# Operand layout of the keys for the hi/lo split score matmuls in the banded attention (groups 0, 1 and the sink branch)

A Trainium2 kernel in Tile, reviewed for correctness before it was run.

## The reference

~~~python
import jax, jax.numpy as jnp
from jax import lax
import numpy as np
D_MODEL = 1024
BATCH = 1
SEQ = 1024
DEPTH = 1
DEC_BATCH = 8
DEC_SEQ = 1
PAST_LEN = 2048
PAGE_SIZE = 128
HEAD_DIM = 64
A_WINDOWS = (128, 512, 2048)
A_DILATIONS = (1, 4, 16)
A_GROUPS = 3
A_HEADS = 8
A_WIDTH = A_HEADS * HEAD_DIM
B_WINDOW = 128
B_HEADS = 8
B_KV_HEADS = 2
B_WIDTH = B_HEADS * HEAD_DIM
B_KV_WIDTH = B_KV_HEADS * HEAD_DIM
BLOCK = 128
NORM_EPS = 1e-6
ALIBI_MAX_EXP = 8.0
IN_SPLITS = (A_WIDTH,) * (3 * A_GROUPS) + (B_WIDTH, B_KV_WIDTH, B_KV_WIDTH, A_WIDTH, B_WIDTH, D_MODEL, D_MODEL)
IN_WIDTH = sum(IN_SPLITS)
SPLIT_POINTS = tuple(int(c) for c in np.cumsum(IN_SPLITS)[:-1])
kernel_name = "dilated_swa_gated_hybrid_step"
def rms_norm(x, gain):
    xf = x.astype(jnp.float32)
    y = xf * lax.rsqrt(jnp.mean(xf * xf, axis=-1, keepdims=True) + NORM_EPS)
    return (y * gain.astype(jnp.float32)).astype(x.dtype)
def alibi_slopes(n_heads, dilation):
    expo = -ALIBI_MAX_EXP * np.arange(1, n_heads + 1, dtype=np.float32) / n_heads
    return (np.exp2(expo) / dilation).astype(np.float32)
def project_inputs(x, norm_gain, w_in, qk_norm_a, qk_norm_b):
    n, t = x.shape[:2]
    h = rms_norm(x, norm_gain)
    parts = jnp.split(jnp.einsum("ntd,de->nte", h, w_in), SPLIT_POINTS, axis=-1)
    heads = lambda a: a.reshape(n, t, -1, HEAD_DIM)
    a_qkv = [(rms_norm(heads(parts[3 * g]), qk_norm_a[g, 0]),
              rms_norm(heads(parts[3 * g + 1]), qk_norm_a[g, 1]),
              heads(parts[3 * g + 2])) for g in range(A_GROUPS)]
    i = 3 * A_GROUPS
    b_qkv = (rms_norm(heads(parts[i]), qk_norm_b[0]),
             rms_norm(heads(parts[i + 1]), qk_norm_b[1]),
             heads(parts[i + 2]))
    gates = tuple(parts[i + 3:])
    return a_qkv, b_qkv, gates
def masked_softmax(s, valid, sink):
    s = jnp.where(valid, s, -jnp.inf)
    lse = jax.nn.logsumexp(s, axis=-1)
    if sink is not None:
        lse = jnp.logaddexp(lse, sink)
    return jnp.exp(s - lse[..., None]), lse
def banded_attention(q, k, v, slopes, sinks, max_delta, dist):
    n, length, n_heads, hd = q.shape
    kh = k.shape[2]
    rep = n_heads // kh
    nb = -(-length // BLOCK)
    pad = nb * BLOCK - length
    blocks = lambda a: jnp.pad(a, ((0, 0), (0, pad), (0, 0), (0, 0))).reshape(n, nb, BLOCK, a.shape[2], hd)
    shift = lambda a: jnp.pad(a, ((0, 0), (1, 0), (0, 0), (0, 0), (0, 0)))[:, :-1]
    qb = blocks(q).reshape(n, nb, BLOCK, kh, rep, hd)
    kb, vb = blocks(k), blocks(v)
    kk = jnp.concatenate([shift(kb), kb], axis=2)
    vv = jnp.concatenate([shift(vb), vb], axis=2)
    s = jnp.einsum("nbqgrd,nbkgd->nbgrqk", qb, kk).astype(jnp.float32) * (hd ** -0.5)
    delta = np.arange(BLOCK)[:, None] + BLOCK - np.arange(2 * BLOCK)[None, :]
    k_abs = np.arange(nb)[:, None] * BLOCK - BLOCK + np.arange(2 * BLOCK)[None, :]
    valid = (delta >= 0)[None] & (delta <= max_delta)[None] & (k_abs[:, None, :] >= 0)
    bias = -jnp.asarray(slopes).reshape(kh, rep)[:, :, None, None] * (delta * dist).astype(np.float32)
    sink = None if sinks is None else sinks.astype(jnp.float32).reshape(kh, rep)[:, :, None]
    p, lse = masked_softmax(s + bias, valid[:, None, None], sink)
    o = jnp.einsum("nbgrqk,nbkgd->nbqgrd", p.astype(v.dtype), vv)
    o = o.reshape(n, nb * BLOCK, n_heads, hd)[:, :length]
    lse = lse.transpose(0, 1, 4, 2, 3).reshape(n, nb * BLOCK, n_heads)[:, :length]
    return o, lse
def dilated_prompt(q, k, v, window, dil):
    n, s_len = q.shape[:2]
    stride = lambda a: a.reshape(n, s_len // dil, dil, *a.shape[2:]).swapaxes(1, 2).reshape(n * dil, s_len // dil, *a.shape[2:])
    unstride = lambda a: a.reshape(n, dil, s_len // dil, *a.shape[2:]).swapaxes(1, 2).reshape(n, s_len, *a.shape[2:])
    o, lse = banded_attention(stride(q), stride(k), stride(v), alibi_slopes(A_HEADS, dil), None, window // dil, dil)
    return unstride(o), unstride(lse)
def decode_attention(q, cache_kv, k_new, v_new, n_keys, dil, slopes, sinks, window):
    n, t_new, n_heads, hd = q.shape
    kh = k_new.shape[2]
    rep = n_heads // kh
    buf_len = cache_kv.shape[1]
    kk = jnp.concatenate([cache_kv[:, :, 0].astype(k_new.dtype), k_new], axis=1)
    vv = jnp.concatenate([cache_kv[:, :, 1].astype(v_new.dtype), v_new], axis=1)
    steps = np.arange(n_keys)
    idx = buf_len + np.arange(t_new)[:, None] - steps[None, :] * dil
    valid = idx >= 0
    idx = np.maximum(idx, 0)
    kg, vg = kk[:, idx], vv[:, idx]
    s = jnp.einsum("ntgrd,ntkgd->ntgrk", q.reshape(n, t_new, kh, rep, hd), kg).astype(jnp.float32) * (hd ** -0.5)
    bias = -jnp.asarray(slopes).reshape(kh, rep)[:, :, None] * (steps * dil).astype(np.float32)
    sink = None if sinks is None else sinks.astype(jnp.float32).reshape(kh, rep)
    p, lse = masked_softmax(s + bias, valid[:, None, None, :], sink)
    o = jnp.einsum("ntgrk,ntkgd->ntgrd", p.astype(vv.dtype), vg).reshape(n, t_new, n_heads, hd)
    keep = min(window, buf_len + t_new)
    new_kv = jnp.stack([kk[:, -keep:], vv[:, -keep:]], axis=2)
    return o, lse.reshape(n, t_new, n_heads), new_kv
def merge_branches(x, o_a_groups, lse_a, o_b, gates, w_branch_a, w_branch_b, w_out):
    n, t = x.shape[:2]
    z_a, z_b, g_a, g_b = gates
    wts = jax.nn.softmax(lse_a, axis=0)
    o_a = jnp.einsum("gnth,gnthd->nthd", wts.astype(o_a_groups.dtype), o_a_groups)
    a = o_a.reshape(n, t, A_WIDTH) * jax.nn.silu(z_a)
    b = o_b.reshape(n, t, B_WIDTH) * jax.nn.silu(z_b)
    mixed = jax.nn.sigmoid(g_a) * jnp.einsum("nte,ed->ntd", a, w_branch_a) \
        + jax.nn.sigmoid(g_b) * jnp.einsum("nte,ed->ntd", b, w_branch_b)
    return x + jnp.einsum("ntd,de->nte", mixed, w_out)
def layer_prompt(x, norm_gain, w_in, qk_norm_a, qk_norm_b, b_sinks, w_branch_a, w_branch_b, w_out):
    a_qkv, (bq, bk, bv), gates = project_inputs(x, norm_gain, w_in, qk_norm_a, qk_norm_b)
    s_len = x.shape[1]
    o_list, lse_list, new_a = [], [], []
    for g in range(A_GROUPS):
        q, k, v = a_qkv[g]
        o, lse = dilated_prompt(q, k, v, A_WINDOWS[g], A_DILATIONS[g])
        o_list.append(o)
        lse_list.append(lse)
        keep = min(A_WINDOWS[g], s_len)
        new_a.append(jnp.stack([k[:, s_len - keep:], v[:, s_len - keep:]], axis=2))
    o_b, _ = banded_attention(bq, bk, bv, alibi_slopes(B_HEADS, 1), b_sinks, B_WINDOW, 1)
    keep = min(B_WINDOW, s_len)
    new_b = jnp.stack([bk[:, s_len - keep:], bv[:, s_len - keep:]], axis=2)
    y = merge_branches(x, jnp.stack(o_list), jnp.stack(lse_list), o_b, gates, w_branch_a, w_branch_b, w_out)
    return y, new_a, new_b
def layer_sample(x, caches_a, cache_b, norm_gain, w_in, qk_norm_a, qk_norm_b, b_sinks, w_branch_a, w_branch_b, w_out):
    a_qkv, (bq, bk, bv), gates = project_inputs(x, norm_gain, w_in, qk_norm_a, qk_norm_b)
    o_list, lse_list, new_a = [], [], []
    for g in range(A_GROUPS):
        q, k, v = a_qkv[g]
        dil = A_DILATIONS[g]
        o, lse, kv = decode_attention(q, caches_a[g], k, v, A_WINDOWS[g] // dil + 1, dil,
                                      alibi_slopes(A_HEADS, dil), None, A_WINDOWS[g])
        o_list.append(o)
        lse_list.append(lse)
        new_a.append(kv)
    o_b, _, new_b = decode_attention(bq, cache_b, bk, bv, B_WINDOW + 1, 1, alibi_slopes(B_HEADS, 1), b_sinks, B_WINDOW)
    y = merge_branches(x, jnp.stack(o_list), jnp.stack(lse_list), o_b, gates, w_branch_a, w_branch_b, w_out)
    return y, new_a, new_b
def setup_inputs(seed: int = 0) -> dict:
    key = jax.random.key(seed)
    ks = jax.random.split(key, 16)
    nrm = lambda k, shape: jax.random.normal(k, shape, dtype=jnp.float32)
    return {
        "x_prompt": nrm(ks[0], (BATCH, SEQ, D_MODEL)),
        "x_sample": nrm(ks[1], (DEC_BATCH, DEC_SEQ, D_MODEL)),
        "cache_a1_kv": nrm(ks[2], (DEPTH, DEC_BATCH, min(A_WINDOWS[0], PAST_LEN), 2, A_HEADS, HEAD_DIM)),
        "cache_a2_kv": nrm(ks[3], (DEPTH, DEC_BATCH, min(A_WINDOWS[1], PAST_LEN), 2, A_HEADS, HEAD_DIM)),
        "cache_a3_kv": nrm(ks[4], (DEPTH, DEC_BATCH, min(A_WINDOWS[2], PAST_LEN), 2, A_HEADS, HEAD_DIM)),
        "cache_b_kv": nrm(ks[5], (DEPTH, DEC_BATCH, min(B_WINDOW, PAST_LEN), 2, B_KV_HEADS, HEAD_DIM)),
        "norm_gain": 1.0 + 0.02 * nrm(ks[6], (DEPTH, D_MODEL)),
        "w_in": nrm(ks[7], (DEPTH, D_MODEL, IN_WIDTH)) * D_MODEL ** -0.5,
        "qk_norm_a": 1.0 + 0.02 * nrm(ks[8], (DEPTH, A_GROUPS, 2, HEAD_DIM)),
        "qk_norm_b": 1.0 + 0.02 * nrm(ks[9], (DEPTH, 2, HEAD_DIM)),
        "b_sinks": nrm(ks[10], (DEPTH, B_HEADS)),
        "w_branch_a": nrm(ks[11], (DEPTH, A_WIDTH, D_MODEL)) * A_WIDTH ** -0.5,
        "w_branch_b": nrm(ks[12], (DEPTH, B_WIDTH, D_MODEL)) * B_WIDTH ** -0.5,
        "w_out": nrm(ks[13], (DEPTH, D_MODEL, D_MODEL)) * D_MODEL ** -0.5,
    }
def reference(x_prompt, x_sample, cache_a1_kv, cache_a2_kv, cache_a3_kv, cache_b_kv, norm_gain, w_in,
              qk_norm_a, qk_norm_b, b_sinks, w_branch_a, w_branch_b, w_out):
    caches_a = (cache_a1_kv, cache_a2_kv, cache_a3_kv)
    y_prompt, y_sample = x_prompt, x_sample
    pa = [[] for _ in range(A_GROUPS)]
    sa = [[] for _ in range(A_GROUPS)]
    pb, sb = [], []
    for layer in range(DEPTH):
        params = (norm_gain[layer], w_in[layer], qk_norm_a[layer], qk_norm_b[layer], b_sinks[layer],
                  w_branch_a[layer], w_branch_b[layer], w_out[layer])
        y_prompt, new_pa, new_pb = layer_prompt(y_prompt, *params)
        y_sample, new_sa, new_sb = layer_sample(y_sample, [c[layer] for c in caches_a], cache_b_kv[layer], *params)
        for g in range(A_GROUPS):
            pa[g].append(new_pa[g])
            sa[g].append(new_sa[g])
        pb.append(new_pb)
        sb.append(new_sb)
    new_a1_prompt, new_a2_prompt, new_a3_prompt = [jnp.stack(r) for r in pa]
    new_a1_sample, new_a2_sample, new_a3_sample = [jnp.stack(r) for r in sa]
    new_b_prompt = jnp.stack(pb)
    new_b_sample = jnp.stack(sb)
    return (y_prompt, y_sample, new_a1_prompt, new_a2_prompt, new_a3_prompt, new_b_prompt,
            new_a1_sample, new_a2_sample, new_a3_sample, new_b_sample)
_drawn_inputs = setup_inputs
def setup_inputs(seed=0):
    import zlib
    import numpy as np
    out = dict(_drawn_inputs(seed))
    spreads = {}
    factors = {'norm_gain': 2.73, 'qk_norm_a': 3.826, 'qk_norm_b': 3.532, 'b_sinks': 2.669}
    for name, (base, spread) in spreads.items():
        noise = np.random.default_rng([zlib.crc32(name.encode()), seed]).standard_normal(out[name].shape)
        drawn = base * np.exp(spread * noise) if base else spread * noise
        out[name] = __import__('jax').numpy.asarray(drawn.astype(out[name].dtype))
    for name, factor in factors.items():
        out[name] = (out[name] * factor).astype(out[name].dtype)
    return out
~~~

## The kernel before

This version passed the check below.

Parts that the change does not touch are left out, as marked.

~~~python
from contextlib import ExitStack
import numpy as np
import concourse.bass as bass
import concourse.tile as tile
from concourse import mybir
from concourse._compat import with_exitstack
from concourse.masks import make_identity
F32 = mybir.dt.float32
F32R = mybir.dt.float32r
BF16 = mybir.dt.bfloat16
AF = mybir.ActivationFunctionType
ALU = mybir.AluOpType
AX = mybir.AxisListType
PSUM = bass.MemoryType.PSUM
DRAM = bass.MemoryType.DRAM
D = 1024
T = 1024
NB = 8
TT = T + NB
KK = D // 128
CH = 344
NCH = 3
WIN = (128, 512, 2048)
DIL = (1, 4, 16)
KEEP = (128, 512, 1024)
EPS = 1e-6
NEG = -1e30
NT_IN = 66
NT_ALL = 82
def tile_order():
    g = [(k, 0, d) for d in range(8) for k in ("ga", "gb")]
    def gates(n):
        return [g.pop(0) for _ in range(n)]
    GB, GA = (2, 1, 2, 1), ((0, 1, 1), (0, 0, 1), (0, 0, 1), (0, 0, 1))
    o = gates(4) + [("k", 3, 0), ("v", 3, 0), ("q", 3, 0)]
# ... lines 36 to 48 left out
ORDER = tile_order()
# ... lines 50 to 52 left out
def hybrid_step(ctx: ExitStack, tc: tile.TileContext, a):
    nc = tc.nc
    ctx.enter_context(tc.manual_schedule())
    def pool(name, **kw):
        return ctx.enter_context(tc.tile_pool(name=name, bufs=1, **kw))
# ... lines 58 to 62 left out
    def psum(tag, bufs, dt=F32, name=None):
        return ps.tile([128, 512], dt, tag=tag, bufs=bufs, name=name or "ps_" + tag)
    ident = cst.tile([128, 128], F32, name="ident")
    make_identity(nc, ident)
    blk = cst.tile([128, 128], F32R, name="blk")
    gain = cst.tile([128, KK], F32, name="gain")
    qkg = cst.tile([128, 8], F32, name="qkg")
    eps = cst.tile([128, 1], F32, name="eps")
    sel = cst.tile([128, 8], F32, name="sel")
    selT = cst.tile([8, 128], F32, name="selT")
    dbias = cst.tile([128, 8, 8], F32, name="dbias")
    dcol = cst.tile([128, 40], F32, name="dcol")
    kcol = cst.tile([128, 8], F32, name="kcol")
    hsel = cst.tile([128, 2], F32, name="hsel")
    nsink = cst.tile([128, 8], F32, name="nsink")
# ... lines 78 to 80 left out
    hi = hp.tile([128, KK, TT], F32R, name="h_hi")
    lo = hp.tile([128, KK, TT], F32R, name="h_lo")
    o_dr = dr.tile([8, 128, TT], F32, name="o_dr")
    st_dr = dr.tile([4, 3, T, 4], F32, name="st_dr")
    g_dr = {(k, d): dr.tile([128, TT], F32, name=f"{k}{d}_dr") for k in ("ga", "gb") for d in range(8)}
    sc_dr = dr.tile([8, 3, 2, T], F32, name="sc_dr")
    W = {}
    stage = {}
    def w_load(n, s=None, ks=slice(0, KK)):
        if n < NT_ALL:
            if n not in stage:
                stage[n] = wp.tile([128, KK, 128], F32, tag="ws", bufs=1, name="w_st") if s is None else s
            nc.sync.dma_start(stage[n][:, ks], a["w"][n][:, ks])
    def w_conv(n, pair=None, ks=slice(0, KK), eng=nc.gpsimd):
        if n < NT_ALL:
            if n not in W:
                W[n] = pair or [wp.tile([128, KK, 128], F32R, tag=t, bufs=2, name="w") for t in ("wh", "wl")]
            s = stage[n][:, ks]
            wh, wl = [w[:, ks] for w in W[n]]
            nc.scalar.activation(wh, s, AF.Copy)
            eng.tensor_tensor(wl, s, wh.bitcast(F32), op=ALU.subtract)
    def cache_copies():
        for g in (2, 1, 0):
            L = WIN[g]
            src, dst = a[f"ca{g}"], a[f"sa{g}"]
            step = 256
            for b in range(NB):
                for r in range(0, L - 1, step):
                    m = min(step, L - 1 - r) * 1024
                    o = b * L + r
                    sides = [bass.AP(tensor=t.tensor, offset=t.offset + x * 1024, ap=[[m // 16, 16], [m // 32, 2], [1, m // 32]])
                             for t, x in ((dst, o), (src, o + 1))]
                    nc.sync.dma_start(*sides)
# ... lines 114 to 120 left out
    def rt(name):
        return bp.tile([128, TT], F32R, tag="B", bufs=18, name=name)
    def ft(name):
        return bp.tile([128, TT], F32, tag="B", bufs=18, name=name)
    ap2 = tc.alloc_tile_pool(name="att", bufs=1, reuse_waits="tile")
    def tmp(tag, shape, dt=F32, bufs=1):
        return ap2.tile(shape, dt, tag=tag, bufs=bufs, name=tag)
    xs = [ft(f"x{k}") for k in range(KK)]
    def cols(j):
        return slice(j * CH, (j + 1) * CH)
    def x_load(j, ks=range(KK)):
        for k in ks:
# ... lines 133 to 137 left out
    roots = [root[:, :CH], tmp("rn", [128, CH], bufs=2), tmp("rn", [128, CH], bufs=2)]
    sq = [room(ft("xsq"), 3) + room(ft("xsq"), 3) + room(root, 2, CH), room(cf, 2, 256)]
    for _ in range(2):
        sq[1] += room(tmp("dkv", [128, 8, 128], bufs=2).rearrange("p k e -> p (k e)"), 2)
    sq[1] += room(tmp("sc", [128, 3, 256], bufs=2).rearrange("p g c -> p (g c)"), 2)
    def sv(j, k):
        return sq[min(j, 1)][k]
    def h_raw(j, k):
        x, c = xs[k][:, cols(j)], cols(j)
        nc.scalar.activation(hi[:, k, c], x, AF.Copy, scale=gain[:, k:k + 1])
        nc.vector.scalar_tensor_tensor(lo[:, k, c], x, gain[:, k:k + 1], hi[:, k, c].bitcast(F32), op0=ALU.mult, op1=ALU.subtract)
    def h_square(j, k):
        nc.scalar.activation(sv(j, k), xs[k][:, cols(j)], AF.Square)
# ... lines 151 to 155 left out
    def h_root(j):
        pm = psum("w", 4)
        nc.tensor.matmul(pm[:, :CH], ones, sv(j, 0), start=True, stop=True)
        t = tmp("sq", [128, CH])
        rsqrt_act(roots[j], t, pm[:, :CH], D)
        rsqrt_dve(roots[j], t, pm[:, :CH], D)
    late = []
    def h_scale(j, k):
        c = cols(j)
        x = xs[k][:, c]
        nc.vector.scalar_tensor_tensor(x, x, gain[:, k:k + 1], roots[j], op0=ALU.mult, op1=ALU.mult)
        nc.scalar.activation(hi[:, k, c], x, AF.Copy)
        late.append(k)
        while late and (late[0] < k or k == KK - 1):
            i = late.pop(0)
            eng = nc.vector if i % 4 == 1 else nc.gpsimd
            eng.tensor_tensor(lo[:, i, c], xs[i][:, c], hi[:, i, c].bitcast(F32), op=ALU.subtract)
    def rsqrt_act(r, t, ssq, n):
        nc.scalar.activation(r, ssq, AF.Ln, scale=1.0 / n, bias=eps)
# ... lines 175 to 179 left out
    def dense_ops(pt, n, ch, ks, src):
        wh, wl = W[n]
        s_hi, s_lo = src
        c = slice(ch * CH, (ch + 1) * CH)
        ops = []
        for k, sk in ks:
            ops += [(wh[:, k], s_hi(sk)[:, c]), (wh[:, k], s_lo(sk)[:, c]), (wl[:, k], s_hi(sk)[:, c])]
        N = len(ops)
        def one(i):
            nc.tensor.matmul(pt[:, :CH], ops[i][0], ops[i][1], start=(i == 0), stop=(i == N - 1))
        return [lambda i=i: one(i) for i in range(N)]
    later, early = {}, {}
    now = [0]
    gens = {"dec": [], "mer": []}
    def after(parts, f, first=False):
        (early if first else later).setdefault(now[0] + parts, []).append(f)
    def spawn(lane, g, parts=1):
        after(parts, lambda: gens[lane].append([g, 0]))
    def step_gen(lane):
        if gens[lane]:
            e = gens[lane][0]
            if e[1] > 0:
                e[1] -= 1
                return
            try:
                e[1] = (next(e[0]) or 1) - 1
            except StopIteration:
                gens[lane].pop(0)
    def run_early():
        for f in early.pop(now[0], ()):
            f()
    def part_end(in_att):
        run_early()
        if in_att:
            att_part(now[0] % 3)
        while now[0] in later:
            for f in later.pop(now[0]):
                f()
        if in_att:
            step_gen("dec")
            step_gen("mer")
        now[0] += 1
    jobs = []
    class Job:
        pass
    def prep_q(j, h):
        if h == 0:
            j.sq = []
        t = rt("q_st")
        j.sq.append(t)
        s = slice(64 * h, 64 * h + 64)
        r = slice(64 - 64 * h, 128 - 64 * h)
        v = j.view(j.q[s, :T])
        nc.scalar.activation(j.view_o(t[s, :T]), v, AF.Copy)
        nc.gpsimd.tensor_tensor(j.view_o(t[r, :T]), v, j.view_o(t[s, :T]).bitcast(F32), op=ALU.subtract)
    def side(t):
        return t[:, :T].rearrange("p (b l k) -> p b l k", l=2, k=128)
    def prep_k2(j, y):
        v = j.k[:, :T].rearrange("p (s r) -> p r s", r=16)[:, 8 * y:8 * y + 8].rearrange("p (b w) s -> p b w s", w=2)
        if y == 0:
            j.sk = [[rt("k_st") for _ in range(2)] for _ in range(2)]
        for h in range(2):
            s = slice(64 * h, 64 * h + 64)
            r = slice(64 - 64 * h, 128 - 64 * h)
            t = side(j.sk[h][y])
            t4 = t.rearrange("p b l (w s) -> p b l w s", s=64)
            nc.gpsimd.memset(t[r, :, 0].bitcast(F32), 0.0)
            nc.scalar.activation(t4[s, :, 0], v[s], AF.Copy)
            nc.vector.tensor_tensor(t4[s, :, 1], v[s], t4[s, :, 0].bitcast(F32), op=ALU.subtract)
            nc.sync.dma_start(t[r, :, 1].bitcast(F32), t[s, :, 0].bitcast(F32))
    def prep_k(j):
        j.kh = rt("k_hi")
        nc.scalar.activation(j.view_o(j.kh[:, :T]), j.view(j.k[:, :T]), AF.Copy)
    def prep_kl(j):
        j.sk = [rt("k_st0"), rt("k_st1")]
        for h in range(2):
            s = slice(64 * h, 64 * h + 64)
            r = slice(64 - 64 * h, 128 - 64 * h)
            nc.vector.tensor_tensor(j.view_o(j.sk[h][s, :T]), j.view(j.k[s, :T]), j.view_o(j.kh[s, :T]).bitcast(F32), op=ALU.subtract)
            nc.sync.dma_start(j.sk[h][r, :T].bitcast(F32), j.kh[s, :T].bitcast(F32))
    def prep_v(j, half):
        if half == 0:
            j.vv = []
        j.vv.append(rt("v"))
        pt = psum("w", 4)
        for i in range(4):
            nc.tensor.transpose(pt[:, 128 * i:128 * i + 128], j.keys(j.v, 4 * half + i), ident)
        def split():
            pv = pt.rearrange("p (x e) -> p x e", e=64)
            o = j.vv[half][:, :T].rearrange("p (x l e) -> p x l e", l=2, e=64)
            nc.scalar.activation(o[:, :, 0], pv, AF.Copy)
            nc.vector.tensor_tensor(o[:, :, 1], pv, o[:, :, 0].bitcast(F32), op=ALU.subtract)
        after(1, split, True)
    def unit_blocks(g, i):
        if g == 2:
            return [(4 * i + b, 4 * i + b, 1) for b in range(4)]
        out = []
        for b in (2 * i, 2 * i + 1):
            first = b == 0 if g in (0, 3) else b % 2 == 0
            out.append((b, b, 1) if first else (b, b - 1, 2))
        return out
    class Unit:
        pass
    def make_units(j):
        us = []
        for h in range(2):
            for i in range(2 if j.g == 2 else 4):
                u = Unit()
                u.j, u.h, u.i = j, h, i
                u.blocks = unit_blocks(j.g, i)
                u.n = 128 * sum(b[2] for b in u.blocks)
                u.last = h == 1 and i == (1 if j.g == 2 else 3)
                us.append(u)
        return us
    def stage_s(u):
        j, h = u.j, u.h
        hd = heads(j.g, j.c)[h]
        s = slice(64 * h, 64 * h + 64)
        u.p = tmp("P", [128, 512], bufs=3)
        if j.g == 2:
            bias = tab3[:, hd]
            for x in range(2):
                pt = psum("w", 4)
                pv = pt.rearrange("p (b l k) -> p b l k", l=2, k=128)
                for y in range(2):
                    b = 2 * x + y
                    qb = 4 * u.i + b
                    nc.tensor.matmul(pt[:, 256 * y:256 * y + 256], j.sq[h][:, 128 * qb:128 * qb + 128],
                                     j.sk[h][u.i][:, 256 * b:256 * b + 256], start=(y == 0), stop=True, skip_group_check=True)
                p = u.p[:, 256 * x:256 * x + 256].rearrange("p (b k) -> p b k", b=2)
                nc.vector.tensor_tensor(p, pv[:, :, 1], bias.unsqueeze(1).to_broadcast([128, 2, 128]), op=ALU.add)
                for y in range(2):
                    nc.vector.tensor_tensor_reduce(out=p[:, y], in0=pv[:, y, 0], in1=p[:, y], scale=-0.125, scalar=3e38,
                                                   op0=ALU.add, op1=ALU.min, accum_out=j.st[:, 4 * u.i + 2 * x + y, h:h + 1])
            after(1, lambda: exps(u))
            return
        pt = psum("w", 4)
        o = 0
        for qb, kb, nk in u.blocks:
            q = slice(128 * qb, 128 * qb + 128)
            k = slice(128 * kb, 128 * (kb + nk))
            nc.tensor.matmul(pt[:, o:o + 128 * nk], j.sq[h][s, q], j.kh[s, k], start=True, stop=False)
            nc.tensor.matmul(pt[:, o:o + 128 * nk], j.sq[h][:, q], j.sk[h][:, k], start=False, stop=True)
            o += 128 * nk
        o = 0
        st = j.st
        for qb, kb, nk in u.blocks:
            c = slice(o, o + 128 * nk)
            bias = tab[:, hd, 256 - 128 * nk:]
            init = nsink[:, hd:hd + 1] if j.g == 3 else 3e38
            nc.vector.tensor_tensor_reduce(out=u.p[:, c], in0=pt[:, c], in1=bias, scale=-0.125, scalar=init,
                                           op0=ALU.add, op1=ALU.min, accum_out=st[:, qb, h:h + 1])
            o += 128 * nk
        after(1, lambda: exps(u))
    def exps(u):
        o, st, h = 0, u.j.st, u.h
        for qb, kb, nk in u.blocks:
            c = slice(o, o + 128 * nk)
            nc.scalar.activation(u.p[:, c], u.p[:, c], AF.Exp, scale=-1.0, bias=st[:, qb, h:h + 1],
                                 accum_out=st[:, qb, 2 + h:3 + h])
            o += 128 * nk
    pts = []
    def stage_t(u):
        j = u.j
        pt = psum("w", 4)
        for o in range(0, u.n, 128):
            nc.tensor.transpose(pt[:, o:o + 128], u.p[:, o:o + 128], ident)
        if not pts:
            pts.extend([(rt("pt_hi"), rt("pt_lo")) for _ in range(2)])
        qb, kb, nk = u.blocks[0]
        f = 128 * qb if j.g == 2 else 256 * qb - 128 * (nk - 1)
        def split():
            if j.g == 2:
                u.pt = pts[u.i][u.h]
                t = u.pt[:, :T].rearrange("p (b l q) -> p b l q", l=2, q=128)
                v = pt.rearrange("p (b q) -> p b q", q=128)
                nc.scalar.activation(t[:, :, 0], v, AF.Copy)
                nc.vector.tensor_tensor(t[:, :, 1], v, t[:, :, 0].bitcast(F32), op=ALU.subtract)
                return
            if j.g == 1:
                (ph, pl), p0 = pts[f // T % len(pts)], f % T
                nc.scalar.activation(ph[:, p0:p0 + 384], pt[:, :384], AF.Copy)
                for d, o, m in (pl, 0, 256), (ph, 256, 128):
                    q0 = p0 + (o if d is pl else 384)
                    nc.vector.tensor_tensor(d[:, q0:q0 + m], pt[:, o:o + m], ph[:, p0 + o:p0 + o + m].bitcast(F32), op=ALU.subtract)
                return
            o = 0
            while o < u.n:
                (ph, pl), p0 = pts[(f + o) // T % len(pts)], (f + o) % T
                m = min(u.n - o, T - p0)
                nc.scalar.activation(ph[:, p0:p0 + m], pt[:, o:o + m], AF.Copy)
                nc.vector.tensor_tensor(pl[:, p0:p0 + m], pt[:, o:o + m], ph[:, p0:p0 + m].bitcast(F32), op=ALU.subtract)
                o += m
        after(1, split, True)
    ob = {}
    def stage_pv(u):
        j, h, i, g = u.j, u.h, u.i, u.j.g
        if g == 2:
            pts2 = [psum("o", 2) for _ in range(2)]
            for x, pt in enumerate(pts2):
                for y in range(2):
                    b = 2 * x + y
                    v0 = 256 * b + 128 * h
                    nc.tensor.matmul(pt[:, 256 * y:256 * y + 256], j.vv[i][:, v0:v0 + 128], u.pt[:, 256 * b:256 * b + 256],
                                     start=(y == 0), stop=True, skip_group_check=True)
            evac_o2(u, pts2)
            return
        if g == 1:
            pt = psum("o", 2)
            (ph, pl), p0 = pts[512 * i // T % len(pts)], 512 * i % T
            va, vb = [j.vv[b // 4][:, 256 * (b % 4) + 128 * h:256 * (b % 4) + 128 * h + 128] for b in (2 * i, 2 * i + 1)]
            nc.tensor.matmul(pt[:, 0:256], va, ph[:, p0:p0 + 256], start=True, stop=True, skip_group_check=True)
            nc.tensor.matmul(pt[:, 0:256], va, pl[:, p0:p0 + 256], start=False, stop=True, skip_group_check=True)
            nc.tensor.matmul(pt[:, 128:384], vb, ph[:, p0 + 256:p0 + 512], start=False, stop=True, skip_group_check=True)
            evac_o1(u, pt)
            return
# ... lines 396 to 399 left out
        for act in acts:
# ... lines 401 to 408 left out
            pt = ob[half]
            c = slice(128 * (qb % 4), 128 * (qb % 4 + nq))
            (ph, pl), p0 = pts[f // T % len(pts)], f % T
            v0 = 256 * (kb % 4) + 128 * h
            for n, src in enumerate((ph, pl)):
                nc.tensor.matmul(pt[:, c], j.vv[kb // 4][:, v0:v0 + 128], src[:, p0:p0 + 128 * nq],
                                 start=(first and n == 0), stop=True, skip_group_check=True)
    def evac_o2(u, pts2):
        j, h = u.j, u.h
# ... lines 418 to 422 left out
        for x in range(2):
            nc.scalar.activation(t[:, x], vs[x][64:128, :, 0], AF.Copy)
            nc.scalar.activation(t2[:, x], vs[x][0:64, :, 1], AF.Copy)
        def add():
            for x in range(2):
                nc.vector.tensor_tensor(t2[:, x], vs[x][0:64, :, 0], t2[:, x], op=ALU.add)
            nc.gpsimd.tensor_tensor(n, t, t2, op=ALU.add)
        after(1, add, True)
    def evac_o1(u, pt):
        j, h, i = u.j, u.h, u.i
# ... lines 433 to 435 left out
        n = j.n[64 * h:64 * h + 64, 256 * i:256 * i + 256]
        nc.scalar.activation(t[:, :256], pt[64:128, :256], AF.Copy)
        nc.scalar.activation(t2, pt[0:64, 256:384], AF.Copy)
        def add():
            nc.vector.tensor_tensor(n, pt[0:64, :256], t[:, :256], op=ALU.add)
            nc.gpsimd.tensor_tensor(n[:, 128:], n[:, 128:], t2, op=ALU.add)
        after(1, add, True)
    def evac_o(u, half):
        j, h = u.j, u.h
        pt = ob.pop(half)
        if j.n is None:
            j.n = ft("n_t")
        t = tmp("ot", [64, 512])
        nc.scalar.activation(t, pt[64:128, :], AF.Copy)
        nc.vector.tensor_tensor(j.n[64 * h:64 * h + 64, 512 * half:512 * half + 512], pt[0:64, :], t, op=ALU.add)
    queue = []
    lane = []
    def lane_pv():
        if lane and lane[0].t is not None and now[0] - lane[0].t >= 2:
            u = lane.pop(0)
            stage_pv(u)
            if u.last:
# ... lines 458 to 465 left out
    def lane_s():
        if queue:
            u = queue.pop(0)
            stage_s(u)
            u.s, u.t = now[0], None
# ... lines 471 to 478 left out
    def merge(c, js):
        G = len(js)
# ... lines 481 to 508 left out
        else:
# ... lines 510 to 512 left out
            for x in range(3):
                nc.vector.tensor_tensor(ss[:, x], sm[:, 0], ml[:, x, :, 0:2], op=ALU.subtract)
            nc.scalar.activation(ss, ss, AF.Exp)
            yield 2
# ... lines 517 to 525 left out
        n = 16 * G
        nc.tensor.transpose(pm[:n, :128], sr[:, :G].rearrange("p g h b -> p (g h b)"), ident)
        row = tmp("mrow", [48, 128], bufs=1)
        nc.vector.tensor_copy(row[:n], pm[:n, :128])
# ... lines 530 to 568 left out
    def dec_rows(g, c, k, v):
# ... lines 570 to 572 left out
        def turn():
            pm = psum("w", 4)
            nc.tensor.transpose(pm[:40, :128], dcol, ident)
            for i, r in enumerate(rs):
                nc.vector.tensor_copy(r, pm[32 * i:32 * i + 8, :128])
# ... lines 578 to 586 left out
    def dec_piece(g, c, kv):
        p = tmp("dkv", [128, 8, 128], bufs=2)
        if g < 3:
            src = a[f"ca{g}"]
            ap = bass.AP(tensor=src.tensor, offset=src.offset + kv * 512 + c * 128,
                         ap=[[8 * DIL[g] * 1024, 128], [DIL[g] * 1024, 8], [1, 128]])
        else:
            src = a["cb"]
            ap = bass.AP(tensor=src.tensor, offset=src.offset + kv * 128, ap=[[8 * 256, 128], [256, 8], [1, 128]])
        nc.sync.dma_start(p, ap)
        return p
    def dec_score(dj, x, g, c, qx, qk):
# ... lines 599 to 603 left out
        pm = psum("w", 4)
        nc.tensor.transpose(pm[:, :128], qx, ident)
        nc.tensor.matmul(pm[:8, 128:130], qk, hsel, start=True, stop=True)
        yield
        qb = tmp("qb", [128, 128])
        nc.scalar.activation(qb, pm[:, :128], AF.Copy)
        nc.vector.tensor_copy(dj.sls[:, x], pm[:8, 128:130])
        yield
# ... lines 612 to 616 left out
    def decode(dj, c, gs, vrow, oc):
        G = len(gs)
# ... lines 619 to 628 left out
        pm = psum("w", 4)
        nc.tensor.transpose(pm[:2, :128], mx, ident)
        m2 = tmp("dm2", [2, 8])
        nc.vector.tensor_reduce(m2, pm[:2, :128].rearrange("p (b k) -> p b k", b=8), axis=AX.X, op=ALU.max)
        yield 4
        pm = psum("w", 4)
        nc.tensor.transpose(pm[:8, :2], m2, ident[:2, :2])
        m8 = tmp("dm8", [8, 2])
        nc.vector.tensor_copy(m8, pm[:8, :2])
        for x in range(G):
            nc.vector.tensor_tensor(m8, m8, sls[:, x], op=ALU.max)
        if gs[0] == 3:
            for h in range(2):
                nc.vector.tensor_tensor(m8[:, h:h + 1], m8[:, h:h + 1], psink[:8, hd[h]:hd[h] + 1], op=ALU.max)
        nc.vector.tensor_tensor(sls[:, :G], sls[:, :G], m8.unsqueeze(1).to_broadcast([8, G, 2]), op=ALU.subtract)
        yield 3
        pm = psum("w", 4)
        nc.tensor.matmul(pm[:, :2], selT, m8, start=True, stop=True)
        yield
        nc.vector.tensor_copy(mx, pm[:, :2])
        for h in range(2):
            nc.vector.tensor_scalar(sco[:, :G, h], sco[:, :G, h], mx[:, h:h + 1], None, op0=ALU.subtract)
        yield
        nc.scalar.activation(sco[:, :G], sco[:, :G], AF.Exp)
# ... lines 653 to 661 left out
        pm = psum("w", 4)
        nc.tensor.matmul(pm[:8, :2], sel, sm, start=True, stop=True)
        yield
        den = tmp("den", [8, 2])
# ... lines 666 to 673 left out
        pm = psum("w", 4)
        nc.tensor.matmul(pm[:, :2], selT, den, start=True, stop=True)
        yield
        nc.vector.tensor_copy(sm, pm[:, :2])
# ... lines 678 to 700 left out
        pm = psum("w", 4)
        nc.tensor.matmul(pm[:, :8], pr[0], sel, start=True, stop=False)
        nc.tensor.matmul(pm[:, :8], pself[0], ident[:8, :8], start=False, stop=True)
        yield
        do = tmp("do", [128, 8])
# ... lines 706 to 708 left out
        merged.add((oc, "d"))
    cur = {}
    rows = {}
    def ev_qk(kind, g, c, ch, pt):
        if ch == 0:
            cur[kind, g, c] = ft(kind + "n")
        dst = cur[kind, g, c]
        col = slice(ch * CH, (ch + 1) * CH)
        gc = 2 * g + (kind == "k")
        s = tmp("sq", [128, CH])
        nc.scalar.activation(s, pt[:, :CH], AF.Square)
        nc.vector.tensor_scalar(dst[:, col], pt[:, :CH], qkg[:, gc:gc + 1], None, op0=ALU.mult)
        sh = tmp("sqh", [128, CH], F32R)
        sl = tmp("sql", [128, CH], F32R)
        nc.scalar.activation(sh, s, AF.Copy)
        after(0, lambda: nc.vector.tensor_tensor(sl, s, sh.bitcast(F32), op=ALU.subtract))
        def ssq():
            pm = psum("w", 4)
            nc.tensor.matmul(pm[:, :CH], blk, sh, start=True, stop=False)
            nc.tensor.matmul(pm[:, :CH], blk, sl, start=False, stop=True)
            r = tmp("rn", [128, CH], bufs=2)
            t = tmp("rt", [128, CH])
            rsqrt_act(r, t, pm[:, :CH], 64)
            def norm():
# ... lines 733 to 744 left out
    def new_job(g, c):
        j = Job()
        j.g, j.c, j.n = g, c, None
        j.st = tmp("st", [128, 8, 4], bufs=6)
        def view(x):
            if g == 1:
                return x.rearrange("p (i r) -> p r i", r=4)
            if g == 2:
                return x.rearrange("p (s r) -> p r s", r=16)
            return x
        def view_o(x):
            if g == 1:
                return x.rearrange("p (r i) -> p r i", r=4)
            if g == 2:
                return x.rearrange("p (r s) -> p r s", r=16)
            return x
        def keys(x, b):
            if g == 1:
                return x[:, :T].rearrange("p (i r) -> p r i", r=4)[:, b // 2, 128 * (b % 2):128 * (b % 2) + 128]
            return x[:, 128 * b:128 * b + 128]
        j.view, j.view_o, j.keys = view, view_o, keys
        return j
    mjobs = {}
    preps = []
    def run_preps():
        if preps and not bq and not any(u.j.g == 3 for u in queue):
            j = preps.pop(0)
            if j.g == 2:
                prep_k2(j, 0)
                after(1, lambda: prep_k2(j, 1))
            else:
                prep_k(j)
                after(1, lambda: prep_kl(j))
            after(2, lambda: prep_q(j, 0))
            after(3, lambda: prep_q(j, 1))
    def after_qk(kind, g, c):
        if g < 3:
            if kind == "k":
                j = new_job(g, c)
                j.q, j.k = cur["q", g, c], cur.pop(("k", g, c))
                keep_out(g, c, 0, j.k)
                preps.append(j)
                cur["job", g, c] = j
                mjobs.setdefault(c, []).append(j)
                if g == 2:
                    j.done = lambda: spawn("mer", merge(c, mjobs.pop(c)), 1)
                else:
                    j.done = lambda: None
        else:
            if kind == "k":
                j = new_job(3, 0)
                j.k = cur[kind, g, c]
                keep_out(3, 0, 0, j.k)
                nc.gpsimd.tensor_copy(kcol, j.k[:, T:TT])
                prep_k(j)
                after(1, lambda: prep_kl(j))
                bjob["k"] = j
            else:
                j = new_job(3, c)
                b = bjob["k"]
                j.q, j.kh, j.sk, j.vv = cur.pop(("q", g, c)), b.kh, b.sk, b.vv
                dj = Job()
                spawn("dec", dec_score(dj, 0, 3, c, *dec_cols(j.q, kcol)), 1)
                spawn("dec", decode(dj, c, [3], [rows[3]], 4 + c), 4)
                j.done = lambda: spawn("mer", merge(c, [j]), 1)
                bq.append(j)
    bq = []
    def ev_v(g, c, ch, pt):
        if ch == 0:
            cur["v", g, c] = ft("v_t")
        v = cur["v", g, c]
        if g == 2:
            vr = v[:, :T].rearrange("p (r s) -> p s r", r=16)
            t = ch * CH
            while t < (ch + 1) * CH:
                r0 = t % 16
                m = min((ch + 1) * CH, T) - t
                o = t - ch * CH
                if t >= T:
                    m = TT - T
                    nc.scalar.activation(v[:, T:], pt[:, o:o + m], AF.Copy)
                elif r0 or m < 16:
                    m = min(16 - r0, m)
                    nc.scalar.activation(vr[:, t // 16, r0:r0 + m], pt[:, o:o + m], AF.Copy)
                else:
                    m = m // 16 * 16
                    nc.scalar.activation(vr[:, t // 16:(t + m) // 16], pt[:, o:o + m].rearrange("p (s r) -> p s r", r=16), AF.Copy)
                t += m
        else:
            nc.scalar.activation(v[:, ch * CH:(ch + 1) * CH], pt[:, :CH], AF.Copy)
        if ch == NCH - 1:
            def fin():
                cur.pop(("v", g, c))
                keep_out(g, c, 1, v)
                if g < 3:
                    j = cur.pop(("job", g, c))
                    j.v = v
                    cols = dec_cols(cur.pop(("q", g, c)), j.k[:, T:TT])
                    if g == 0:
                        cur["dj"] = Job()
                        cur["vr"] = []
                    cur["vr"].append(dec_rows(g, c, j.k, v))
                    spawn("dec", dec_score(cur["dj"], g, g, c, *cols), 1)
                    wait = 6 if c == 0 and g == 0 else 0
                    after(wait + 1, lambda: queue.extend(make_units(j)))
                    if g == 2:
                        spawn("dec", decode(cur["dj"], c, [0, 1, 2], cur["vr"], c), 4)
                else:
                    j = bjob["k"]
                    j.v = v
                    wait = 0
                    rows[3] = dec_rows(3, 0, cur.pop(("k", 3, 0)), v)
                after(wait + 1, lambda: prep_v(j, 0))
                after(wait + 2, lambda: prep_v(j, 1))
            after(1 if g < 3 else 6, fin)
    def pull_b():
        if bq and len(queue) < 6:
            j = bq.pop(0)
            prep_q(j, 0)
            after(2, lambda: prep_q(j, 1))
# ... lines 865 to 872 left out
    def ev_z(k, ch, pt):
        nxt = k + 1 if k != 7 else 0
        if ch == 0:
            if k not in oz:
                oz_load(k)
            ab[k] = (rt("ab_hi"), rt("ab_lo"))
        elif nxt not in oz and nxt != 4 and {(nxt, "m"), (nxt, "d")} <= merged:
            oz_load(nxt)
        col = slice(ch * CH, (ch + 1) * CH)
        s = tmp("sq", [128, CH])
        o = oz[k][:, col]
        nc.scalar.activation(s, pt[:, :CH], AF.Sigmoid)
        nc.vector.tensor_tensor(s, s, pt[:, :CH], op=ALU.mult)
        nc.vector.tensor_tensor(o, o, s, op=ALU.mult)
        def split():
            nc.scalar.activation(ab[k][0][:, col], o, AF.Copy)
            nc.gpsimd.tensor_tensor(ab[k][1][:, col], o, ab[k][0][:, col].bitcast(F32), op=ALU.subtract)
        if len(ab) == KK and ch == NCH - 1:
            split()
        else:
            after(1, split, True)
    def ev_g(kind, d, ch, pt):
        t = tmp(("sq", "rt", "rn")[ch], [128, CH], bufs=2 if ch == 2 else 1)
        nc.scalar.activation(t, pt[:, :CH], AF.Copy)
        nc.sync.dma_start(g_dr[kind, d][:, ch * CH:(ch + 1) * CH], t)
    tail = {}
    gates = {}
    def open_tail():
        tail["p"] = tc.alloc_tile_pool(name="tail", bufs=1, reuse_waits="tile")
    def g_load(d):
        if d < 8:
            for kind in ("ga", "gb"):
                t = gates[kind, d] = tail["p"].tile([128, TT], F32, tag="G", bufs=4, name="sg")
# ... lines 906 to 911 left out
    def ev_br(d, ch, pa, pb):
        col = slice(ch * CH, (ch + 1) * CH)
        m = tail["p"].tile([128, CH], F32, tag="mx", bufs=2, name="mx")
        t = tail["p"].tile([128, CH], F32, tag="mt", bufs=2, name="mt")
        nc.vector.tensor_tensor(m, pa[:, :CH], gates["ga", d][:, col], op=ALU.mult)
        nc.vector.tensor_tensor(t, pb[:, :CH], gates["gb", d][:, col], op=ALU.mult)
        nc.gpsimd.tensor_tensor(m, m, t, op=ALU.add)
        nc.scalar.activation(hi[:, d, col], m, AF.Copy)
        nc.vector.tensor_tensor(lo[:, d, col], m, hi[:, d, col].bitcast(F32), op=ALU.subtract)
    xres = {}
    def ev_out(d, ch, pt):
        if ch == 0:
            xres[d] = tail["p"].tile([128, TT], F32, tag="G", bufs=4, name="xres")
            nc.sync.dma_start(xres[d], a["xT"][:, d])
        col = slice(ch * CH, (ch + 1) * CH)
        nc.vector.tensor_tensor(xres[d][:, col], pt[:, :CH], xres[d][:, col], op=ALU.add)
        nc.sync.dma_start(a["yT"][d, :, col], xres[d][:, col])
    H = (lambda k: hi[:, k], lambda k: lo[:, k])
# ... lines 930 to 975 left out
    def load_consts():
        nc.sync.dma_start(qkg, a["qkg"])
        nc.sync.dma_start(blk_f, a["blk"])
        nc.sync.dma_start(psink, bass.AP(tensor=a["sinks"].tensor, offset=a["sinks"].offset, ap=[[0, 128], [1, 8]]))
        nc.sync.dma_start(sel, a["sel"])
        nc.sync.dma_start(selT, a["selT"])
# ... lines 982 to 994 left out
    NW = 4
# ... lines 996 to 1007 left out
    def ev_raw(n, pt):
        t = (tmp("P", [128, 512], bufs=3) if n else tmp("ot2", [128, 512]))[:, :CH]
        nc.scalar.activation(t, pt[:, :CH], AF.Copy)
        def scale():
            nc.gpsimd.tensor_tensor(t, t, roots[0], op=ALU.mult)
# ... lines 1013 to 1021 left out
    nc.sync.dma_start(gain, a["gain"])
    w_load(0, ks=slice(0, 4))
    x_load(0, range(0, 2))
    w_load(0, ks=slice(4, KK))
    x_load(0, range(2, 4))
    w_load(1, wide(ft("w_st")))
    x_load(0, range(4, KK))
    nc.vector.memset(ones, 1.0)
    nc.vector.tensor_scalar(gain, gain, -0.5 / D, None, op0=ALU.mult)
    w_conv(0, ks=slice(0, 4), eng=nc.vector)
    h_raw(0, 0)
    h_raw(0, 1)
    w_conv(0, ks=slice(4, KK))
    h_raw(0, 2)
    h_raw(0, 3)
# ... lines 1037 to 1042 left out
    for k in range(4, KK):
        h_raw(0, k)
    w_conv(2, [wide(rt("w")) for _ in range(2)])
    squares(1)
    w_conv(3, [wide(rt("w")) for _ in range(2)])
    w_load(NW)
    e = [mm(0, 0), mm(1, 0)]
# ... lines 1050 to 1108 left out
def _lay_in(i):
# ... lines 1110 to 1117 left out
    ZA, ZB = B0 + 512 + 256, B0 + 512 + 256 + 512
    GA, GB = ZB + 512, ZB + 512 + 1024
# ... lines 1120 to 1165 left out
_OUTS = {
# ... lines 1167 to 1184 left out
def kernel(**inputs):
    import concourse.bacc as _bacc
    from concourse.bass_utils import run_bass_kernel_spmd as _run
    nc = _bacc.Bacc("TRN2", target_bir_lowering=False, num_devices=1)
    arrays = _lay_in(inputs)
    args = {}
    for k, v in arrays.items():
        args[k] = nc.dram_tensor("in_" + k, v.shape, mybir.dt.from_np(v.dtype), kind="ExternalInput").ap()
    for k, s in _OUTS.items():
        args[k] = nc.dram_tensor("out_" + k, s, F32, kind="ExternalOutput").ap()
# ... lines 1195 to 1199 left out
~~~

## The change

The scores are products of values split into a high and a low float32r part. The change stores the keys as two stacked 128-row operands per head: `ka` holds the high part on the head's own rows and the low part on the other half, and `sk` holds the reverse. Both score matmuls then contract all 128 rows against the same stationary block `j.sq[h][:, q]`. All four partial products are summed, and the 64-row matmul goes away.

~~~diff
--- before.py
+++ after.py
@@ -247,17 +247,23 @@
             nc.scalar.activation(t4[s, :, 0], v[s], AF.Copy)
             nc.vector.tensor_tensor(t4[s, :, 1], v[s], t4[s, :, 0].bitcast(F32), op=ALU.subtract)
             nc.sync.dma_start(t[r, :, 1].bitcast(F32), t[s, :, 0].bitcast(F32))
     def prep_k(j):
-        j.kh = rt("k_hi")
-        nc.scalar.activation(j.view_o(j.kh[:, :T]), j.view(j.k[:, :T]), AF.Copy)
+        j.ka = [rt("k_a0"), rt("k_a1")]
+        for h in range(2):
+            s = slice(64 * h, 64 * h + 64)
+            nc.scalar.activation(j.view_o(j.ka[h][s, :T]), j.view(j.k[s, :T]), AF.Copy)
     def prep_kl(j):
-        j.sk = [rt("k_st0"), rt("k_st1")]
+        j.sk = [rt("k_b0"), rt("k_b1")]
         for h in range(2):
             s = slice(64 * h, 64 * h + 64)
             r = slice(64 - 64 * h, 128 - 64 * h)
-            nc.vector.tensor_tensor(j.view_o(j.sk[h][s, :T]), j.view(j.k[s, :T]), j.view_o(j.kh[s, :T]).bitcast(F32), op=ALU.subtract)
-            nc.sync.dma_start(j.sk[h][r, :T].bitcast(F32), j.kh[s, :T].bitcast(F32))
+            nc.sync.dma_start(j.sk[h][r, :T].bitcast(F32), j.ka[h][s, :T].bitcast(F32))
+            nc.vector.tensor_tensor(j.view_o(j.sk[h][s, :T]), j.view(j.k[s, :T]), j.view_o(j.ka[h][s, :T]).bitcast(F32), op=ALU.subtract)
+        for h in range(2):
+            s = slice(64 * h, 64 * h + 64)
+            r = slice(64 - 64 * h, 128 - 64 * h)
+            nc.sync.dma_start(j.ka[h][r, :T].bitcast(F32), j.sk[h][s, :T].bitcast(F32))
     def prep_v(j, half):
         if half == 0:
             j.vv = []
         j.vv.append(rt("v"))
@@ -293,9 +299,8 @@
         return us
     def stage_s(u):
         j, h = u.j, u.h
         hd = heads(j.g, j.c)[h]
-        s = slice(64 * h, 64 * h + 64)
         u.p = tmp("P", [128, 512], bufs=3)
         if j.g == 2:
             bias = tab3[:, hd]
             for x in range(2):
@@ -317,9 +322,9 @@
         o = 0
         for qb, kb, nk in u.blocks:
             q = slice(128 * qb, 128 * qb + 128)
             k = slice(128 * kb, 128 * (kb + nk))
-            nc.tensor.matmul(pt[:, o:o + 128 * nk], j.sq[h][s, q], j.kh[s, k], start=True, stop=False)
+            nc.tensor.matmul(pt[:, o:o + 128 * nk], j.sq[h][:, q], j.ka[h][:, k], start=True, stop=False)
             nc.tensor.matmul(pt[:, o:o + 128 * nk], j.sq[h][:, q], j.sk[h][:, k], start=False, stop=True)
             o += 128 * nk
         o = 0
         st = j.st
@@ -801,9 +806,9 @@
                 bjob["k"] = j
             else:
                 j = new_job(3, c)
                 b = bjob["k"]
-                j.q, j.kh, j.sk, j.vv = cur.pop(("q", g, c)), b.kh, b.sk, b.vv
+                j.q, j.ka, j.sk, j.vv = cur.pop(("q", g, c)), b.ka, b.sk, b.vv
                 dj = Job()
                 spawn("dec", dec_score(dj, 0, 3, c, *dec_cols(j.q, kcol)), 1)
                 spawn("dec", decode(dj, c, [3], [rows[3]], 4 + c), 4)
                 j.done = lambda: spawn("mer", merge(c, [j]), 1)
~~~

## The check

The check is the build for the chip, then a run in the instruction-level simulator with its race detector on. The run must end, and the outputs must be finite and agree with the reference within bounds. The ways it can end:

A. it passes
B. a data race: two accesses to the same memory (SBUF, PSUM or DRAM) that nothing orders, a PSUM bank conflict among them
C. a semaphore race: a wait that different increments can meet, or an increment or clear that is not ordered with a wait and can change what the wait sees
D. deadlock or hang: instructions wait on each other for ever, whether the build finds the cycle, the simulator stops, or the run times out
E. NaN or inf turns up in an output or on the way
F. wrong values: finite, but they differ from the reference by more than the check allows
G. a read of memory that was never written or still holds another tile's data, or an access out of bounds
H. the build refuses the kernel: no space, an operand or instruction that the hardware rules do not allow, or a check of the builder such as low-precision accumulation
I. the chip stops the program with an error

## The review, before the run

**Algebra.** `prep_q` puts q_hi on rows `s` and q_lo on rows `r`. After the change `ka[h]` is k_hi on `s` and k_lo on `r`, while `sk[h]` is k_lo on `s` and k_hi on `r`. The first matmul gives q_hi·k_hi + q_lo·k_lo and the second gives q_hi·k_lo + q_lo·k_hi. That is the full product, with one more small term than before. Safe.

**Coverage of writes.** Rows `s` of `ka` come from `nc.scalar.activation`, and rows `r` from the last DMA of `prep_kl`. Rows `r` of `sk` come from the first DMA, and rows `s` from the vector subtract. All columns of `:T` are written, and the matmuls read only below T. Safe.

**Order.** The chain is ACT writes `ka[s]`, DMA and DVE read it, DVE writes `sk[s]`, DMA copies that to `ka[r]`, and PE reads both. Every edge goes through a tracked tile, so semaphores are generated. On the sync queue the last two DMAs wait for DVE work issued earlier. That can hold up weight loads behind them but closes no cycle by itself.

**Legality.** In the subtract, `j.k[s]`, `ka[h][s]` and `sk[h][s]` all start at partition 64h, so the inputs share a quadrant. DMAs that bitcast float32r to F32 on both sides already existed. The `view_o` rearrangements on 64-row slices were already used by the old subtract.

**PSUM.** The pair keeps `start=True, stop=False`, then `start=False, stop=True`, on the same columns. Each later block's start clears the bank's written bits, as the PSUM page of the Trainium skill says, but earlier blocks are already closed. Unchanged and safe.

**Sink branch handover.** `j.ka` is bound to `b.ka`, which is set in `prep_k`, earlier than `sk`. All shown uses of `kh` are replaced.

**Slots of tag "B".** This place deserves the least trust. `rt` and `ft` share `bufs=18`, and neither call changes. Keys for groups 0, 1 and 3 needed three tiles (`k_hi`, `k_st0`, `k_st1`) and now need four. Each slot is 1032 × 4 = 4128 bytes per partition, and none was added.

`manual_schedule` appears to fix the issue order on each engine, so a first write cannot wait for a reader that comes later in the code on the same engine, or that needs work behind the write. With live tiles in code order at or below 18, no such wait arises.

Estimate at a handover from group 0 to group 1, where key preparation overlaps the last score units:
- `pts`: 4 tiles, held throughout attention.
- Old job: keys 3, `sq` 2, `vv` 2, `n` 1, so 8.
- New job: q, k, v 3 and its keys 3, so 6.

That is already 18 before the change. With four key tiles on each side it is 20, or 19 if the old keys have just been released.

The end of the sink branch looks similar:
- `pts` 4.
- Sink `vv` 2 and two `n` tiles.
- Up to five q/k/v tiles of the next groups, held because `run_preps` waits for `not bq` and for no group-3 unit in the queue.
- New keys 3 and `sq` 2.

That is 18 before the change and 19 after. The sink keys also stay live across all four query tiles, one slot wider.

Group 2 used four key tiles already, but its neighbours had three, so its old fit does not show room for 4 + 4.

The exact lifetimes depend on `tile_order`, `att_part` and the merge steps, which are left out. Eighteen may instead have been set by the start (eight `xs` tiles plus staged weights) or by the gating phase (sixteen `ab` tiles plus `oz`), which would leave slack in attention. Nothing shown proves that slack. If it is missing, the first write of a key, query or value tile waits for a slot whose last reader comes later, and the build likely finds the deadlock.

**Numerics and NaN.** Masking, the softmax shift and the sinks are untouched, and accuracy should improve slightly.

Chances: A 34%, B 2%, C 1%, D 54%, E 1%, F 2%, G 2%, H 3%, I 1%.

Forecast: D

## The result

The version deadlocked.

~~~text
DeadlockException: Deadlock detected!
Tile ps_w_4227 (needed by I-4228, InstMatmult from kernel.py::272) is waiting for a slot of tag 'w' of pool 'ps' (bufs=4); all of that tag's slots are held by ps_w_4139, ps_w_4185, ps_w_4197, ps_w_4222.
Tile q_st_4161 (needed by I-4162, InstActivation from kernel.py::233) is waiting for a slot of tag 'B' of pool 'bp' (bufs=18); all of that tag's slots are held by k_a0_4065, k_a1_3487, k_a1_4066, k_b0_4105, k_b1_3531, k_b1_4106, n_t_3260, n_t_4049, pt_hi_1300, pt_hi_1302, pt_lo_1301, pt_lo_1303, q_st_3593, q_st_4136, qn_3552, v_3663, v_3694, v_t_3976.
If the tiles on a line above must be live at the same time, raise bufs= for their tag or give some of them another tag.
  line 1200, in kernel: with tile.TileContext(nc) as tc:
~~~

## The repair

A later version passed the same check. Against the failing version:

~~~diff
--- before.py
+++ after.py
@@ -338,91 +338,98 @@
         after(1, lambda: exps(u))
     def exps(u):
         o, st, h = 0, u.j.st, u.h
         for qb, kb, nk in u.blocks:
             c = slice(o, o + 128 * nk)
             nc.scalar.activation(u.p[:, c], u.p[:, c], AF.Exp, scale=-1.0, bias=st[:, qb, h:h + 1],
                                  accum_out=st[:, qb, 2 + h:3 + h])
             o += 128 * nk
     pts = []
+    turn_pt, ring_base = [0], [0]
+    def pt_of(u, f):
+        t = pts[(u.base + f // 512) % 3]
+        return t, f % 512
     def stage_t(u):
         j = u.j
+        if u.i == 0 or j.g == 2:
+            ring_base[0] = turn_pt[0]
+        u.base = ring_base[0]
+        turn_pt[0] += 1
         pt = psum("w", 4)
         for o in range(0, u.n, 128):
             nc.tensor.transpose(pt[:, o:o + 128], u.p[:, o:o + 128], ident)
         if not pts:
-            pts.extend([(rt("pt_hi"), rt("pt_lo")) for _ in range(2)])
+            pts.extend([rt("pt") for _ in range(3)])
         qb, kb, nk = u.blocks[0]
-        f = 128 * qb if j.g == 2 else 256 * qb - 128 * (nk - 1)
+        f = 256 * qb - 128 * (nk - 1)
         def split():
             if j.g == 2:
-                u.pt = pts[u.i][u.h]
+                u.pt = pts[u.base % 3]
                 t = u.pt[:, :T].rearrange("p (b l q) -> p b l q", l=2, q=128)
                 v = pt.rearrange("p (b q) -> p b q", q=128)
                 nc.scalar.activation(t[:, :, 0], v, AF.Copy)
                 nc.vector.tensor_tensor(t[:, :, 1], v, t[:, :, 0].bitcast(F32), op=ALU.subtract)
                 return
             if j.g == 1:
-                (ph, pl), p0 = pts[f // T % len(pts)], f % T
-                nc.scalar.activation(ph[:, p0:p0 + 384], pt[:, :384], AF.Copy)
-                for d, o, m in (pl, 0, 256), (ph, 256, 128):
-                    q0 = p0 + (o if d is pl else 384)
-                    nc.vector.tensor_tensor(d[:, q0:q0 + m], pt[:, o:o + m], ph[:, p0 + o:p0 + o + m].bitcast(F32), op=ALU.subtract)
+                t, _ = pt_of(u, f)
+                nc.scalar.activation(t[:, :384], pt[:, :384], AF.Copy)
+                for q0, o, m in (512, 0, 256), (384, 256, 128):
+                    nc.vector.tensor_tensor(t[:, q0:q0 + m], pt[:, o:o + m], t[:, o:o + m].bitcast(F32), op=ALU.subtract)
                 return
             o = 0
             while o < u.n:
-                (ph, pl), p0 = pts[(f + o) // T % len(pts)], (f + o) % T
-                m = min(u.n - o, T - p0)
-                nc.scalar.activation(ph[:, p0:p0 + m], pt[:, o:o + m], AF.Copy)
-                nc.vector.tensor_tensor(pl[:, p0:p0 + m], pt[:, o:o + m], ph[:, p0:p0 + m].bitcast(F32), op=ALU.subtract)
+                t, p0 = pt_of(u, f + o)
+                m = min(u.n - o, 512 - p0)
+                nc.scalar.activation(t[:, p0:p0 + m], pt[:, o:o + m], AF.Copy)
+                nc.vector.tensor_tensor(t[:, 512 + p0:512 + p0 + m], pt[:, o:o + m], t[:, p0:p0 + m].bitcast(F32), op=ALU.subtract)
                 o += m
         after(1, split, True)
     ob = {}
     def stage_pv(u):
         j, h, i, g = u.j, u.h, u.i, u.j.g
         if g == 2:
             pts2 = [psum("o", 2) for _ in range(2)]
             for x, pt in enumerate(pts2):
                 for y in range(2):
                     b = 2 * x + y
                     v0 = 256 * b + 128 * h
                     nc.tensor.matmul(pt[:, 256 * y:256 * y + 256], j.vv[i][:, v0:v0 + 128], u.pt[:, 256 * b:256 * b + 256],
                                      start=(y == 0), stop=True, skip_group_check=True)
             evac_o2(u, pts2)
             return
         if g == 1:
             pt = psum("o", 2)
-            (ph, pl), p0 = pts[512 * i // T % len(pts)], 512 * i % T
+            t, _ = pt_of(u, 512 * i)
             va, vb = [j.vv[b // 4][:, 256 * (b % 4) + 128 * h:256 * (b % 4) + 128 * h + 128] for b in (2 * i, 2 * i + 1)]
-            nc.tensor.matmul(pt[:, 0:256], va, ph[:, p0:p0 + 256], start=True, stop=True, skip_group_check=True)
-            nc.tensor.matmul(pt[:, 0:256], va, pl[:, p0:p0 + 256], start=False, stop=True, skip_group_check=True)
-            nc.tensor.matmul(pt[:, 128:384], vb, ph[:, p0 + 256:p0 + 512], start=False, stop=True, skip_group_check=True)
+            nc.tensor.matmul(pt[:, 0:256], va, t[:, 0:256], start=True, stop=True, skip_group_check=True)
+            nc.tensor.matmul(pt[:, 0:256], va, t[:, 512:768], start=False, stop=True, skip_group_check=True)
+            nc.tensor.matmul(pt[:, 128:384], vb, t[:, 256:512], start=False, stop=True, skip_group_check=True)
             evac_o1(u, pt)
             return
         acts = {0: [(0, 0, 2, 0)],
                 1: [(1, 1, 2, 256), (2, 2, 2, 512)],
                 2: [(3, 3, 1, 768), ("end", 0), (3, 4, 1, 896), (4, 4, 2, 1024)],
                 3: [(5, 5, 2, 1280), (6, 6, 2, 1536), (7, 7, 1, 1792), ("end", 1)]}[i]
         for act in acts:
             if act[0] == "end":
                 evac_o(u, act[1])
                 continue
             kb, qb, nq, f = act
             half = qb // 4
             first = half not in ob
             if first:
                 ob[half] = psum("o", 2)
             pt = ob[half]
             c = slice(128 * (qb % 4), 128 * (qb % 4 + nq))
-            (ph, pl), p0 = pts[f // T % len(pts)], f % T
+            t, p0 = pt_of(u, f)
             v0 = 256 * (kb % 4) + 128 * h
-            for n, src in enumerate((ph, pl)):
-                nc.tensor.matmul(pt[:, c], j.vv[kb // 4][:, v0:v0 + 128], src[:, p0:p0 + 128 * nq],
+            for n in range(2):
+                nc.tensor.matmul(pt[:, c], j.vv[kb // 4][:, v0:v0 + 128], t[:, 512 * n + p0:512 * n + p0 + 128 * nq],
                                  start=(first and n == 0), stop=True, skip_group_check=True)
     def evac_o2(u, pts2):
         j, h = u.j, u.h
         if j.n is None:
             j.n = ft("n_t")
         t, t2 = [tmp(k, [s, 512])[:64].rearrange("p (x b q) -> p x b q", x=2, q=128) for k, s in (("ot", 64), ("ot2", 128))]
         n = j.n[64 * h:64 * h + 64, 512 * u.i:512 * u.i + 512].rearrange("p (x b q) -> p x b q", x=2, q=128)
         vs = [pt.rearrange("p (b l q) -> p b l q", l=2, q=128) for pt in pts2]
         for x in range(2):
~~~

## Which parts matter

Each of these was run through the same check:

- only the part of the repair at lines 347 to 349 (from `def stage_t(u):`) of the failing version: deadlocked, as before
- only the part of the repair at lines 353 to 358 (from `pts.extend([(rt("pt_hi"), rt("pt_lo")) for _ in range(2)])`) of the failing version: was refused by the build ("ValueError: too many values to unpack (expected 2) /   line 1110, in hybrid_step: slot(n, ch) /   line 969, in slot: run_early()")
- the repair without its part at lines 365 to 369 (from `(ph, pl), p0 = pts[f // T % len(pts)], f % T`) of the failing version: was refused by the build ("ValueError: too many values to unpack (expected 2) /   line 1118, in hybrid_step: slot(n, ch) /   line 977, in slot: run_early()")
- the repair without its part at lines 373 to 376 (from `(ph, pl), p0 = pts[(f + o) // T % len(pts)], (f + o) % T`) of the failing version: was refused by the build ("ValueError: too many values to unpack (expected 2) /   line 1117, in hybrid_step: slot(n, ch) /   line 976, in slot: run_early()")
- the repair without its part at lines 394 to 398 (from `(ph, pl), p0 = pts[512 * i // T % len(pts)], 512 * i % T`) of the failing version: was refused by the build ("ValueError: too many values to unpack (expected 2) /   line 214, in part_end: att_part(now[0] % 3) /   line 490, in att_part: lane_pv()")
- the repair without its part at lines 416 to 419 (from `(ph, pl), p0 = pts[f // T % len(pts)], f % T`) of the failing version: was refused by the build ("ValueError: too many values to unpack (expected 2) /   line 214, in part_end: att_part(now[0] % 3) /   line 490, in att_part: lane_pv()")

## Why

**The fault.** In `prep_k` the change replaces one tile, `j.kh = rt("k_hi")`, with two, `j.ka = [rt("k_a0"), rt("k_a1")]`. `prep_kl` still takes two. A job of group 0, 1 or 3 therefore needs four key tiles instead of three, while `rt` and `ft` still share tag "B" with `bufs=18`.

**Counting the message.** The 18 holders sort as follows:
- `pts`: `pt_hi` ×2 and `pt_lo` ×2, so 4. They are allocated once and used by every job.
- Older job: `k_a1_3487`, `k_b1_3531`, `q_st_3593`, `v_3663`, `v_3694`, so 5. Its head-0 operands are already released.
- Newer job: `k_a0_4065`, `k_a1_4066`, `k_b0_4105`, `k_b1_4106`, `q_st_4136`, `qn_3552`, `v_t_3976`, so 7.
- `n_t_3260` and `n_t_4049`, so 2.

The waiter `q_st_4161` is the second query tile of the newer job (line 233, the activation in `prep_q`). It would be the nineteenth tile.

With the old layout at the same moment, the older job would also have held two key tiles, the shared `k_hi` and `k_st1`. The newer job would have held three instead of four. That makes 17 held, and the waiter would have taken the last slot. This assumes the same lifetimes, but it agrees with the earlier version passing.

**The cycle, in code order.** This takes the numbers as creation order and each engine as running in order under `manual_schedule`.
1. All 18 holders were created before I-4162, where ScalarE stops.
2. I-4228 stands after it. It is the transpose in `prep_v` (line 272), where TensorE stops because all four "w" tiles are held. `ps_w_4185`, `ps_w_4197` and `ps_w_4222` were created after the waiter and `ps_w_4139` shortly before it. On this reading the drain of at least one of them must wait, directly or through another engine, for I-4162 or for ScalarE work behind it.
3. The older job's key and query tiles are still held, so their last score matmuls must stand after I-4228.

ScalarE thus waits for readers on TensorE, and TensorE waits for drains behind ScalarE. On this reading the "w" line is a consequence of the stall.

**The repair.** `pts.extend([rt("pt") for _ in range(3)])` takes three "B" tiles where `pts.extend([(rt("pt_hi"), rt("pt_lo")) for _ in range(2)])` took four. For groups 0 and 3 each tile keeps the high part in columns 0–511 and the low part in 512–1023; for group 1 the high part takes columns 0–383 and the low part 512–767 and 384–511. At the counted moment 17 tiles are held and the waiter fits. This is a cure that gives back the one slot the keys took at that moment. The price is a ring of three 512-column windows instead of four.

The counters (`u.base`, `turn_pt`) choose which of the three tiles a unit uses. Applied alone, the part at lines 347 to 349 deadlocked as before. The other edits adapt the users of `pts`. Leaving out any one that was tried gave "too many values to unpack", which shows they must move together and tests no slot count. No run isolates the slot saving.

The repair keeps the four key tiles, the 128-row matmuls and the reordered key DMAs, so those are not faults in themselves.

**Not settled.** The evidence does not show the groups and pair index of the two jobs, what each held "w" tile was for, or the exact last readers of the holders. Raising `bufs` to 19, as the message suggests, is not run. It would cost another 4128 bytes per partition, and the room left in SBUF is not shown.

## On a chip

The build stops inside `tile.TileContext`, so no program reaches a chip. If the same waits were put into a program, the engines would wait on each other and hang: the Trainium skill's page "Debugging Trainium Hangs" names an unsatisfiable set of dependencies or semaphore waits as a cause of hangs. No run on a chip is shown.

## The review in hindsight

The review chose D for the right reason. The deciding step was "Keys for groups 0, 1 and 3 needed three tiles (`k_hi`, `k_st0`, `k_st1`) and now need four", set against an unchanged `bufs=18`. It also named a query tile as a possible waiter.

Its arithmetic for the handover has real flaws. "With four key tiles on each side it is 20, or 19 if the old keys have just been released" treats a job's keys as one block. On its own list, releasing all four old keys would give 16, not 19.

Keys are in fact released per head. The shown `make_units` runs all units of head 0 before head 1, and of these key tiles `stage_s` reads only `j.ka[h]` and `j.sk[h]`. Partway through head 1 the older job holds two key tiles in either layout, so the growth at that moment is one, on the newer job's side.

The estimate also kept the newer job's `k`, which no longer appears among the holders. It left out that job's own `sq` tiles, one of which became the waiter, and a second `n` tile. It counted two old `sq` tiles where one was left. Together these errors cancelled to 18 before the change, which matches the 17 held tiles plus the waiter.

Calling PSUM "Unchanged and safe" concerned the accumulation flags, and nothing in the result contradicts it. The message does not show in which order the two tags ran out; on the reading above, the "w" shortage follows ScalarE's stop.

## What to carry to other kernels

When a change adds a tile to a shared tag, count the live tiles of that tag at the handover between two jobs, including buffers held for the whole phase and the tiles the new job has yet to write. Release tiles one by one according to their last reader: a tile shared by two heads lives until the second head ends, while per-head tiles leave separately. In a deadlock message that names two tags, check whether one shortage follows from the other; here the repair that gave back one slot of "B" cured both with "w" left at four.
